# A change to a kernel

A Trainium2 kernel in Tile. Each change is traced through the code before it is run; then its result is given, and at the end why.

## The inputs

From the reference program:

~~~python
D_MODEL = 1024
BATCH = 1
SEQ = 512
DEPTH = 2
DEC_BATCH = 1
DEC_SEQ = 256
PAST_LEN = 128
GRID_W = 64
HEAD_DIM = 64
NA_HEADS = 8
NA_WIDTH = NA_HEADS * HEAD_DIM
NA_WIN_H_MAX = 8
NA_WIN_W = 16
GQA_Q_HEADS = 8
GQA_KV_HEADS = 2
GQA_Q_WIDTH = GQA_Q_HEADS * HEAD_DIM
GQA_KV_WIDTH = GQA_KV_HEADS * HEAD_DIM
ROPE_AXIS_DIM = HEAD_DIM // 2
ROPE_THETA = 10000.0
Q_BLOCK = 128
EPS = 1e-6
IN_SPLITS = (NA_WIDTH, NA_WIDTH, NA_WIDTH, NA_WIDTH,
             GQA_Q_WIDTH, GQA_KV_WIDTH, GQA_KV_WIDTH, GQA_Q_WIDTH,
             D_MODEL, D_MODEL)
D_IN = sum(IN_SPLITS)
kernel_name = "hybrid_natten_gqa_axial_encoder"
_drawn_inputs = setup_inputs
def setup_inputs(seed: int = 0) -> dict:
    key = jax.random.key(seed)
    ks = jax.random.split(key, 16)
    f32 = jnp.float32
    d = D_MODEL
    nrm = lambda k, shape: jax.random.normal(k, shape, dtype=f32)
    return {
        "x_prompt": nrm(ks[0], (BATCH, SEQ, d)),
        "x_sample": nrm(ks[1], (DEC_BATCH, DEC_SEQ, d)),
        "c_prompt": nrm(ks[2], (BATCH, d)),
        "c_sample": nrm(ks[3], (DEC_BATCH, d)),
        "norm_g": 1.0 + 0.02 * nrm(ks[4], (DEPTH, d)),
        "w_ada": nrm(ks[5], (DEPTH, d, 3 * d)) * (0.5 * d ** -0.5),
        "b_ada": 0.01 * nrm(ks[6], (DEPTH, 3 * d)),
        "w_in": nrm(ks[7], (DEPTH, d, D_IN)) * d ** -0.5,
        "b_gate": 0.01 * nrm(ks[8], (DEPTH, 2 * d)),
        "rpb": 0.02 * nrm(ks[9], (DEPTH, NA_HEADS, 2 * NA_WIN_H_MAX - 1, 2 * NA_WIN_W - 1)),
        "q_norm_g": 1.0 + 0.02 * nrm(ks[10], (DEPTH, HEAD_DIM)),
        "k_norm_g": 1.0 + 0.02 * nrm(ks[11], (DEPTH, HEAD_DIM)),
        "w_pa": nrm(ks[12], (DEPTH, NA_WIDTH, d)) * NA_WIDTH ** -0.5,
        "w_pb": nrm(ks[13], (DEPTH, GQA_Q_WIDTH, d)) * GQA_Q_WIDTH ** -0.5,
        "w_out": nrm(ks[14], (DEPTH, d, d)) * d ** -0.5,
        "final_g": 1.0 + 0.02 * nrm(ks[15], (d,)),
    }
def setup_inputs(seed=0):
    import zlib
    import numpy as np
    out = dict(_drawn_inputs(seed))
    spreads = {}
    factors = {'norm_g': 8.0,
     'b_ada': 8.0,
     'b_gate': 8.0,
     'rpb': 8.0,
     'q_norm_g': 8.0,
     'k_norm_g': 8.0,
     'final_g': 2.847}
    for name, (base, spread) in spreads.items():
        noise = np.random.default_rng([zlib.crc32(name.encode()), seed]).standard_normal(out[name].shape)
        drawn = base * np.exp(spread * noise) if base else spread * noise
        out[name] = __import__('jax').numpy.asarray(drawn.astype(out[name].dtype))
    for name, factor in factors.items():
        out[name] = (out[name] * factor).astype(out[name].dtype)
    return out
~~~

## The kernel

This version passes the check below. Parts that the changes do not touch are left out, as marked.

~~~python
from contextlib import ExitStack
import concourse.bass as bass
import concourse.tile as tile
from concourse import mybir
from concourse._compat import with_exitstack
F32 = mybir.dt.float32
F32R = mybir.dt.float32r
BF16 = mybir.dt.bfloat16
I32 = mybir.dt.int32
AF = mybir.ActivationFunctionType
ALU = mybir.AluOpType
AX = mybir.AxisListType
D = 1024
KC = 8
NP = 512
NS = 256
NT = NP + NS
DEPTH = 2
EPS = 1e-6
NGEN = 24
RPB_LEN = 1184
SC = dict(
# ... lines 23 to 29 stand in the diff
    RQ=31,
    QF=4,
    QT=10,
    QTT=2,
    QS=5,
    QST=13,
    KF=5,
    KT=14,
    SGQ=16,
    RG=83,
    SR0=90,
    SR1=40,
    AHS=3,
    TL=3,
    DP=5,
    DPE=4,
)
SIDE = ((0, 2), (1, 1), (1, 0), (1, 2))
@with_exitstack
def trunk(ctx: ExitStack, tc: tile.TileContext, xT, xq, wst, wad, wsd, vec, gain, trig, mask, eye, rpb, yT):
    nc = tc.nc
    A, V, G, T, S = nc.scalar, nc.vector, nc.gpsimd, nc.tensor, nc.sync
    const = ctx.enter_context(tc.tile_pool(name="const", bufs=1))
    hidp = ctx.enter_context(tc.tile_pool(name="hidp", bufs=1))
    wp = ctx.enter_context(tc.tile_pool(name="wp", bufs=2))
    vp = ctx.enter_context(tc.tile_pool(name="vp", bufs=2))
    genp = ctx.enter_context(tc.tile_pool(name="genp", bufs=1))
    ppool = ctx.enter_context(tc.tile_pool(name="ppool", bufs=4))
    ptp = ctx.enter_context(tc.tile_pool(name="ptp", bufs=2))
    up = ctx.enter_context(tc.tile_pool(name="up", bufs=1))
    bmp = ctx.enter_context(tc.tile_pool(name="bmp", bufs=2))
    smp = ctx.enter_context(tc.tile_pool(name="smp", bufs=6))
    drp = ctx.enter_context(tc.tile_pool(name="drp", bufs=1, space=bass.MemoryType.DRAM))
    ps_acc = ctx.enter_context(tc.tile_pool(name="ps_acc", bufs=3, space=bass.MemoryType.PSUM))
    ps_s = ctx.enter_context(tc.tile_pool(name="ps_s", bufs=2, space=bass.MemoryType.PSUM))
    ps_t = ctx.enter_context(tc.tile_pool(name="ps_t", bufs=2, space=bass.MemoryType.PSUM))
    ps_o = ctx.enter_context(tc.tile_pool(name="ps_o", bufs=1, space=bass.MemoryType.PSUM))
    ident = const.tile([128, 128], F32, name="ident")
    ones = const.tile([128, 128], F32, name="ones")
    masks = const.tile([128, 4, 256], BF16, name="masks")
    vecs = const.tile([128, 120], F32, name="vecs")
    cst = const.tile([128, 128], F32R, name="cst")
    c32 = const.tile([128, 8, 32], F32, name="c32")
    csil = const.tile([128, 3, 16], F32, name="csil")
    ada_t = {}
    for l in range(DEPTH):
        for k in ("a", "shift", "gate"):
            ada_t[l, k] = const.tile([128, 8, 2], F32, name=f"ada_{k}{l}")
    bgh = const.tile([128, 32], F32, name="bgh")
    bhalf = const.tile([128, 16], F32, name="bhalf")
    sel = const.tile([128, 4], F32, name="sel")
    eps = const.tile([128, 1], F32, name="eps")
    scrap = const.tile([128, 1], F32, name="scrap")
    onehot = const.tile([128, 19], F32R, name="onehot")
    def v_c():
        return vecs[:, 0:16]
    def v_ng(l):
        return vecs[:, 16 + 8 * l:24 + 8 * l]
    def v_bada(l, s):
        o = 32 + 24 * l + 8 * s
        return vecs[:, o:o + 8]
    v_fg = vecs[:, 112:120]
    def pitch(ap):
        return ap.ap[0]
    def mm(out, lhsT, rhs, start, stop):
        T.matmul(out=out, lhsT=lhsT, rhs=rhs, start=start, stop=stop, skip_group_check=True)
    free = [f"g{i}" for i in range(NGEN)]
    owner = {}
    def galloc(shape, dtype, name):
        tag = free.pop(0)
        t = genp.tile(shape, dtype, tag=tag, name=name)
        owner[id(t)] = (tag, t)
        return t
    def gfree(t):
        tag, _ = owner.pop(id(t))
        free.append(tag)
    step_no = [0]
    later = {}
    slots = []
    credit = [0.0]
# ... lines 110 to 117 left out
        for fn in later.pop(step_no[0], []):
            fn()
    def slot_one():
        for fn in slots.pop(0):
# ... lines 122 to 144 left out
        for fn in side.pop(0):
# ... lines 146 to 171 left out
    def split_one(now=True):
        low_all()
        if done_split[0] >= len(splits):
            return
        name, k = splits[done_split[0]]
        i = done_split[0]
        w_load(i + 1)
        hi = wp.tile([128, 1024], F32R, tag="whi", name="whi", bufs=4)
        lo = wp.tile([128, 1024], F32R, tag="wlo", name="wlo", bufs=4)
        wts.setdefault(name, []).append((hi, lo))
        r = raws.pop(i)
        A.activation(out=hi, in_=r, func=AF.Copy)
        done_split[0] += 1
        def low():
            key = f"{name[0]}{name[2] if len(name) > 2 else ''}{k}"
            eng = G if key in SC["PW"] and (name[1] or name[0] != "va") else V
            eng.tensor_sub(out=lo, in0=r, in1=hi.bitcast(F32))
            if i > 1:
                w_load(i + 3)
        lows.append(low)
        if now:
            low_all()
    lows = []
    def low_all():
        while lows:
            lows.pop(0)()
    def need_split(name):
        a, n = chunk_of[name]
        while done_split[0] < a + n:
            split_one()
        low_all()
    def need_unit(name, k):
        while done_split[0] <= chunk_of[name][0] + k:
            split_one()
        low_all()
# ... lines 207 to 209 left out
    def ahead(name):
        a, n = chunk_of[name]
        nxt = a + n
        if done_split[0] <= nxt + 1 and done_split[0] >= nxt and nxt < len(splits):
            nm = splits[nxt][0]
            nn = chunk_of[nm][1]
            if done_split[0] < nxt + nn:
                split_one(False)
                defer(2, low_all)
    hid = {}
    RNG = ((0, NP), (NP, NS))
    def hid_t(l, g, k, x, rb, st, own=False):
        n = RNG[g][1]
        t1 = x if own else galloc([128, n], F32, "t1")
        V.scalar_tensor_tensor(out=t1, in0=x, scalar=ada_t[l, "a"][:, k, g:g + 1],
                               in1=rb, op0=ALU.mult, op1=ALU.mult)
        st[k] = t1
    def hid_hi(l, g, k, st):
# ... lines 228 to 230 left out
        A.activation(out=hi, in_=st[k], func=AF.Identity, bias=ada_t[l, "shift"][:, k, g:g + 1])
        hid[g, k] = (hi, lo)
    def hid_lo(l, g, k, st):
        t1 = st.pop(k)
        hi, lo = hid[g, k]
        V.scalar_tensor_tensor(out=lo, in0=t1, scalar=ada_t[l, "shift"][:, k, g:g + 1],
                               in1=hi.bitcast(F32), op0=ALU.add, op1=ALU.subtract)
        if id(t1) in owner:
            gfree(t1)
    def hid_chain(l, g, xs):
        cell = {}
        st = {}
        out = rms_chain(g, cell)
# ... lines 244 to 255 left out
    def out_chain(g, xs):
        cell = {}
        o, n = RNG[g]
        out = rms_chain(g, cell)
        def piece(k):
            y = galloc([128, n], F32, "y")
            V.scalar_tensor_tensor(out=y, in0=xs[g][k], scalar=v_fg[:, k:k + 1],
                                   in1=cell["rb"], op0=ALU.mult, op1=ALU.mult)
# ... lines 264 to 274 left out
    def sumsq_add(k, x, g, late=False, eng=V):
        o, n = RNG[g]
        if k == 0:
            a = galloc([128, n], F32, "ssq")
            ssq[g] = a
            A.activation(out=a, in_=x, func=AF.Square)
        else:
            q = galloc([128, n], F32, "sq")
            A.activation(out=q, in_=x, func=AF.Square)
            def add():
                eng.tensor_add(out=ssq[g], in0=ssq[g], in1=q)
                gfree(q)
            if late:
                defer(1, add)
            else:
                add()
    def newton_parts(x, n):
        y = smp.tile([128, n], F32, tag=f"ny{n}", name="ny", bufs=1)
        a = smp.tile([128, n], F32, tag=f"na{n}", name="na", bufs=1)
        def first():
            V.tensor_scalar(out=y.bitcast(I32), in0=x.bitcast(I32), scalar1=1, scalar2=None,
                            op0=ALU.logical_shift_right)
            V.tensor_scalar(out=y.bitcast(I32), in0=y.bitcast(I32), scalar1=-1, scalar2=0x5F3759DF,
                            op0=ALU.mult, op1=ALU.add)
        def refine():
            V.scalar_tensor_tensor(out=a, in0=y, scalar=-0.5, in1=y, op0=ALU.mult, op1=ALU.mult)
            V.tensor_mul(out=a, in0=a, in1=x)
            V.scalar_tensor_tensor(out=y, in0=a, scalar=1.5, in1=y, op0=ALU.add, op1=ALU.mult)
# ... lines 303 to 305 left out
        for fn in parts:
            fn()
        return y
    def rms_chain(g, cell):
        o, n = RNG[g]
        nt = n // 128
        def a_():
            acc = ssq.pop(g)
            ps = ps_t.tile([128, nt], F32, tag="t", name="ssps")
            for i in range(nt):
                mm(ps[:, i:i + 1], acc[:, 128 * i:128 * i + 128], ones[:, 0:1], i == 0, i == nt - 1)
            gfree(acc)
            cell["ps"] = ps
        def b_():
            ms = smp.tile([128, nt], F32, tag="ms", name="ms")
            V.tensor_scalar(out=ms, in0=cell["ps"], scalar1=1.0 / D, scalar2=EPS, op0=ALU.mult, op1=ALU.add)
            cell["r"] = newton(ms, nt)
        def c_():
            rb = ps_s.tile([128, n], F32, tag="s", name="rb")
            r = cell["r"]
            for i in range(nt):
                mm(rb[:, 128 * i:128 * i + 128], r[:, i:i + 1].to_broadcast([128, 128]), ident, i == 0, i == nt - 1)
            cell["rb"] = rb
        return [[a_], [b_], [], [c_]]
    def ada_fin(l, sec, i, pt, n=2):
# ... lines 331 to 336 left out
        elif sec == 1:
            src = smp.tile([128, n, 2], F32, tag=f"adasum{n}", name="adasum")
            V.tensor_add(out=src, in0=pt, in1=b)
            gg = v_ng(l)[:, sl].unsqueeze(2).to_broadcast([128, n, 2])
            V.scalar_tensor_tensor(out=dst, in0=src, scalar=1.0, in1=gg, op0=ALU.add, op1=ALU.mult)
        else:
            bh = bhalf[:, 8 * l + n * i:8 * l + n * i + n].unsqueeze(2).to_broadcast([128, n, 2])
            V.scalar_tensor_tensor(out=dst, in0=pt, scalar=0.5, in1=bh, op0=ALU.mult, op1=ALU.add)
    def ada_rows(acc):
        rows = smp.tile([128, 256], F32, tag="otmp", name="rows", bufs=1)
        A.activation(out=rows, in_=acc, func=AF.Copy)
# ... lines 348 to 353 left out
    def ada_side(groups, ahead_):
# ... lines 355 to 363 left out
        def add(n, u):
            h, kc = divmod(u, KC)
            r = raw.pop((n, u))
            for g in range(2):
                c = csil[:, 2, 2 * kc + g:2 * kc + g + 1]
                if kc == 0:
                    acc[n, h, g] = galloc([128, 512], F32, "adaacc")
                    V.tensor_scalar(out=acc[n, h, g], in0=r, scalar1=c, scalar2=None, op0=ALU.mult)
                else:
                    V.scalar_tensor_tensor(out=acc[n, h, g], in0=r, scalar=c, in1=acc[n, h, g],
                                           op0=ALU.mult, op1=ALU.add)
        def parts(n, h):
            for g in range(2):
# ... lines 377 to 379 left out
                A.activation(out=hi, in_=a, func=AF.Copy)
# ... lines 381 to 392 left out
        def to_rows(grp):
            rows = smp.tile([128, NP], F32, tag="otmp", name="arows", bufs=1)
            A.activation(out=rows[0:4 * len(grp), :], in_=cell[grp][0:4 * len(grp), :], func=AF.Copy)
# ... lines 396 to 409 left out
        for grp in groups:
            for n in grp:
                for u in range(16):
# ... lines 413 to 415 left out
                    at(k, lambda n=n, u=u: add(n, u))
# ... lines 417 to 456 left out
    def wide_pass(name, groups, evac, alloc, first=True):
        for n, tiles in enumerate(groups):
            cur = {}
            for q in range(4):
                for j, i in enumerate(tiles):
                    def f(q=q, j=j, i=i, n=n, tiles=tiles, cur=cur):
# ... lines 463 to 469 left out
                        if j == len(tiles) - 1:
                            if n == 0 and first and q < 2 and done_split[0] <= chunk_of[name][0] + q + 2:
                                split_one(False)
                                defer(1, low_all)
# ... lines 474 to 477 left out
    def feat_chunk(name, src, nk, evac, ksteps=2, groups=(0, 1), keep=False, sep=False, late=False):
        cur = {}
        per = ksteps
        def mms(out, m, g, k, st):
# ... lines 482 to 488 left out
            ms = slice(128 * m, 128 * m + 128)
            mm(out, hi[:, ms], xh[:, sl], st, False)
            mm(out, hi[:, ms], xl[:, sl], False, False)
            mm(out, lo[:, ms], xh[:, sl], False, k == nk - 1)
# ... lines 493 to 527 left out
    def evac_v(t, acc):
# ... lines 529 to 531 left out
        for i in range(2):
# ... lines 533 to 537 left out
            A.activation(out=hi_o, in_=src, func=AF.Copy)
# ... lines 539 to 557 left out
    def evac_q(Q, hp, src, sl, fold=False, scale=0.125):
# ... lines 559 to 566 left out
        for s, a, b in pieces:
# ... lines 568 to 571 left out
            A.activation(out=h, in_=s, func=AF.Copy, scale=scale)
            defer(1, lambda h=h, lo=lo, s=s: V.scalar_tensor_tensor(
                out=lo, in0=s, scalar=scale, in1=h.bitcast(F32), op0=ALU.mult, op1=ALU.subtract))
    def evac_k(Kh, Kl, hp, src, sl):
# ... lines 576 to 578 left out
        A.activation(out=h, in_=src[p0:p0 + 64], func=AF.Copy)
        A.activation(out=Kh[p1:p1 + 64, sl], in_=src[p0:p0 + 64], func=AF.Copy)
# ... lines 581 to 584 left out
    def evac_o1(hp, op, n):
        p0 = 64 * hp
        p1 = 64 - p0
        tmp = smp.tile([128, NP], F32, tag="otmp", name="otmp", bufs=1)
        A.activation(out=tmp[p0:p0 + 64, 0:n], in_=op[p1:p1 + 64, 0:n], func=AF.Copy, scale=0.5)
        return tmp
    def evac_o2(dst, hp, op, tmp, o, n):
        p0 = 64 * hp
        V.scalar_tensor_tensor(out=dst[p0:p0 + 64, o:o + n], in0=op[p0:p0 + 64, 0:n], scalar=0.5,
                               in1=tmp[p0:p0 + 64, 0:n], op0=ALU.mult, op1=ALU.add)
    def evac_pt1(t):
        h = ptp.tile([128, 2, 256], F32R, tag="pth", name="pth")
        A.activation(out=h, in_=t, func=AF.Copy)
# ... lines 598 to 600 left out
        V.tensor_sub(out=lo, in0=t, in1=h.bitcast(F32))
        return h, lo
    def bm_build(l, h):
# ... lines 604 to 613 left out
        def add(o, mk, u, r):
            G.tensor_tensor(out=o.rearrange("p (c r) -> p c r", r=r), in0=u,
                            in1=mk.rearrange("p (c r) -> p c r", r=r), op=ALU.add)
        add(bm[:, 0, :], masks[:, 0, :], pv(0, 32), 8)
        add(bm[:, 1, 0:128], masks[:, 1, 0:128], pv(8, 16), 8)
        add(bm[:, 1, 128:256], masks[:, 1, 128:256], pv(8, 16), 8)
        add(bm[:, 2, 0:160], masks[:, 2, 0:160], sv(8, 40), 4)
        G.tensor_copy(out=bm[:, 2, 160:256], in_=masks[:, 2, 160:256])
        add(bm[:, 3, 96:256], masks[:, 3, 96:256], sv(0, 40), 4)
        G.tensor_copy(out=bm[:, 3, 0:96], in_=masks[:, 3, 0:96])
        return bm
    def na_slots(l, h, base, Q, Kh, Kl, v4, dst, on_done, first):
# ... lines 626 to 647 left out
        def bias_max(u):
            sp = st.pop(("s", u))
            P = ppool.tile([128, 2, 256], F32, tag="p", name="p")
            ss = smp.tile([128, 8], F32, tag="ss", name="ss")
            bm = st["bm"]
            for j in range(2):
                bi = (1, 0, 0, 0, 2, 3)[2 * u + j]
                V.tensor_tensor_reduce(out=P[:, j, :], in0=sp[:, j, :], in1=bm[:, bi, :], scale=-1.0,
                                       scalar=3e38, op0=ALU.add, op1=ALU.min, accum_out=ss[:, j:j + 1])
            st["p", u] = (P, ss)
        def exps(u):
            P, ss = st["p", u]
            for j in range(2):
                A.activation(out=P[:, j, :], in_=P[:, j, :], func=AF.Exp, scale=-1.0,
                             bias=ss[:, j:j + 1], accum_out=ss[:, 2 + j:3 + j])
        def norm(u):
            P, ss = st["p", u]
            V.reciprocal(out=ss[:, 4:6], in_=ss[:, 2:4])
            if roping[0]:
                for j in range(2):
                    V.tensor_scalar(out=P[:, j, :], in0=P[:, j, :], scalar1=ss[:, 4 + j:5 + j], scalar2=None,
                                    op0=ALU.mult)
# ... lines 670 to 745 left out
    def gqa_slots(base, h, vg, dst, on_done):
# ... lines 747 to 768 left out
        def rowmax(i):
            sp = st["s", i]
            ss = smp.tile([128, 8], F32, tag="ss", name="gss")
# ... lines 772 to 777 left out
        def exps(i):
            sp, ss = st["s", i]
            P = ppool.tile([128, 512], F32, tag="p", name="gp")
            if i < 4:
                A.activation(out=P, in_=sp, func=AF.Exp, bias=ss[:, 0:1], accum_out=ss[:, 2:3])
            else:
                for j in range(2):
                    A.activation(out=P[:, 256 * j:256 * j + 256], in_=sp[:, 256 * j:256 * j + 256], func=AF.Exp,
                                 bias=ss[:, j:j + 1], accum_out=ss[:, 2 + j:3 + j])
            st["p", i] = P
        def norm(i):
            _, ss = st.pop(("s", i))
            P = st["p", i]
            n = 1 if i < 4 else 2
            w = 512 // n
            V.reciprocal(out=ss[:, 4:4 + n], in_=ss[:, 2:2 + n])
            pv_ = P.rearrange("p (a b) -> p a b", a=n)
            G.tensor_mul(out=pv_, in0=pv_, in1=ss[:, 4:4 + n].unsqueeze(2).to_broadcast([128, n, w]))
        def trans(half, w):
            t = ps_t.tile([128, 2, 256], F32, tag="t", name="gtp")
            for q in range(2):
                for j in range(2):
                    if half < 2:
                        b = 2 * w + q
                        src = st["p", 2 * half + j][:, 128 * b:128 * b + 128]
                    else:
                        src = st["p", 4][:, 256 * j + 128 * q:256 * j + 128 * q + 128]
                    T.transpose(t[:, q, 128 * j:128 * j + 128], src, ident)
            st["t", half, w] = t
        def ev(half, w):
            st["pt", half, w] = evac_pt1(st["t", half, w])
        def el(half, w):
            st["pt", half, w] = evac_pt2(st.pop(("t", half, w)), st["pt", half, w])
        def pv(half):
            o = ps_o.tile([128, NP], F32, tag="o", name="go")
            nb = 4 if half < 2 else 2
            n = 0
            for b in range(nb):
                for pt in st["pt", half, b // 2]:
                    mm(o[:, 0:256], vg[:, (b if half < 2 else 4 + b), vi, :], pt[:, b % 2, :], n == 0, n == 2 * nb - 1)
                    n += 1
            st["o", half] = o
        def o1(half):
            st["tmp"] = evac_o1(hp, st["o", half], 256)
        def o2(half):
            evac_o2(dst[h // 2], hp, st.pop(("o", half)), st.pop("tmp"), 256 * half, 256)
        for i, k in enumerate((0, 2, 4, 6, 8)):
            at(k, lambda i=i: scores(i))
            at(k + 1, lambda i=i: rowmax(i))
            at(k + 2, lambda i=i: exps(i))
            at(k + 3, lambda i=i: norm(i))
        at(9, on_done)
        for k, hw in ((7, (0, 0)), (8, (0, 1)), (12, (1, 0)), (13, (1, 1)), (17, (2, 0))):
            at(k, lambda hw=hw: trans(*hw))
            at(k + 1, lambda hw=hw: ev(*hw))
            at(k + 2, lambda hw=hw: el(*hw))
        for k, half in ((12, 0), (17, 1), (21, 2)):
            at(k, lambda half=half: pv(half))
            at(k + 1, lambda half=half: o1(half))
            at(k + 2, lambda half=half: o2(half))
    bms = {}
    roping = [False]
    GQ = []
    GK = []
    slots_abs = []
    def push_slots(upto=None):
        n = len(slots_abs) if upto is None else min(upto, len(slots_abs))
        while pushed[0] < n:
            slots.append(slots_abs[pushed[0]])
            pushed[0] += 1
    pushed = [0]
    order = []
    for l in range(DEPTH):
        order += [("va", l)]
        order += [("pair", l, p) for p in range(4)]
        order += [("qb", l), ("kvb", l)]
        order += [("za", l, 0), ("za", l, 1)]
        for i in range(4):
            order += [("ga", l, i), ("pa", l, i)]
        order += [("zb", l, 0), ("zb", l, 1)]
        for i in range(4):
            order += [("gb", l, i), ("pb", l, i)]
        order += [("wo", l, i) for i in range(4)] + [("wor", l, i) for i in range(2)]
    for nm in order:
        plan_chunk(nm, 1 if nm[0] in ("pa", "pb") else 4 if nm[0] in WIDE else 2)
    assert pos[0] == n_half, (pos[0], n_half)
    todo = list(order)
    def nxt(name):
        assert todo.pop(0) == name, name
    with tc.manual_schedule():
# ... lines 868 to 873 stand in the diff
        G.memset(c32s, 0.0)
# ... lines 875 to 886 stand in the diff
        V.tensor_add(out=sel, in0=sel, in1=ident[:, 64:68])
        V.tensor_add(out=sel, in0=sel, in1=ident[:, 96:100])
        for l in range(DEPTH):
            V.tensor_scalar(out=bhalf[:, 8 * l:8 * l + 8], in0=v_bada(l, 2), scalar1=0.5, scalar2=None, op0=ALU.mult)
        V.tensor_scalar(out=bgh, in0=vecs[:, 80:112], scalar1=0.5, scalar2=None, op0=ALU.mult)
        jobs = []
        def job(eng, dur, deps, fn, rank=0.0, at=0.0):
            jobs.append(dict(eng=eng, dur=dur, deps=list(deps), fn=fn, rank=rank, at=at, n=len(jobs)))
            return len(jobs) - 1
        def run_jobs(lag=0.22):
            done, t_free, queue = {}, dict(PE=0.0, ACT=0.0, DVE=0.0, POOL=0.0), list(jobs)
            out = []
            while queue:
                best = None
                for j in queue:
                    if any(d not in done for d in j["deps"]):
                        continue
                    ready = max([j["at"]] + [done[d] + (0.02 if jobs[d]["eng"] == j["eng"] else lag) for d in j["deps"]])
                    start = max(ready, t_free.get(j["eng"], 0.0))
                    key = (start, j["rank"], j["n"])
                    if best is None or key < best[0]:
                        best = key, j
                (start, _, _), j = best
                done[j["n"]] = start + j["dur"]
                if j["eng"] in t_free:
                    t_free[j["eng"]] = start + j["dur"]
                out.append((start, j["n"], j["fn"]))
                queue.remove(j)
            n0, until = SC["WARM"]
            t = 1.2 + 0.43 * min(n0, 9) + 0.227 * max(n0 - 9, 0)
            for j in sorted((j for j in jobs if j["eng"] == "PE"), key=lambda j: done[j["n"]]):
                start = done[j["n"]] - j["dur"]
                while t + 0.5 < min(start, until):
                    out.append((t, -1, lambda: warm(1)))
                    t += 0.3
                t = max(t, done[j["n"]])
            warm(n0)
            for _, _, fn in sorted(out + plan, key=lambda p: p[:2]):
                fn()
        plan = []
        def load_x(k):
            S.dma_start(out=xs[0][k], in_=xT[128 * k:128 * k + 128, 0:NP])
        dma = [0.0]
        def load(units, fn):
            t = SC["T0"] + SC["U"] * dma[0]
            dma[0] += units
            plan.append((t - SC["LA"], -1, fn))
            return t + SC["U"] * units
        quarter = {}
        def q_load(sec, k):
            raw = galloc([128, 2, 256], F32, "adaraw")
            S.dma_start(out=raw, in_=wad[sec, k])
            quarter[sec, k] = raw
        acc_of = {}
        def q_mul(sec, k):
            i, q = divmod(k, 4)
            if q == 1:
                pool, tag = (ps_s, "s") if sec else (ps_t, "t")
                acc_of[sec, i] = pool.tile([128, 256], F32, tag=tag, name="adap")
            acc = acc_of[sec, i]
            raw = [quarter.pop((sec, k - 1)), quarter.pop((sec, k))]
            for g in range(4):
                mm(acc[32 * g:32 * g + 32, :], c32[:, 2 * q - 2 + g, :], raw[g // 2][:, g % 2, :], q == 1, q == 3)
            for t_ in raw:
                gfree(t_)
        rows_of = {}
        def c_rows(sec, i):
            rows_of[sec, i] = ada_rows(acc_of.pop((sec, i)))
        def c_col(sec, i):
            rows_of[sec, i] = ada_col(rows_of[sec, i])
        def c_fin(sec, i):
            ada_fin(0, sec, i, rows_of.pop((sec, i)))
        jfin, jrow = {}, {}
        last_fin = []
        first_q = []
        def q_plan(sec, i):
            deps = [jrow[sec, i - 1]] if i else []
            for k in range(4 * i, 4 * i + 4):
                t = load(1, lambda k=k: q_load(sec, k))
                if k % 2:
                    m = job("PE", 0.6, deps, lambda k=k: q_mul(sec, k), 0, t)
# ... lines 968 to 970 left out
            jrow[sec, i] = job("ACT", 0.4, [m], lambda: c_rows(sec, i), 0)
            c = job("PE", 0.5, [jrow[sec, i]] + last_fin, lambda: c_col(sec, i), 0)
            jfin[sec, i] = job("DVE", 0.4, [c], lambda: c_fin(sec, i), 0)
            last_fin[:] = [jfin[sec, i]]
        def both(i, ks):
            def fn():
                if ks[0] == (1, 4 * i + 1):
                    acc_of[i] = ps_s.tile([128, 256], F32, tag="s", name="adap")
                for sec, kk in ks:
                    q = kk % 4
                    raw = [quarter.pop((sec, kk - 1)), quarter.pop((sec, kk))]
                    for g in range(4):
                        mm(acc_of[i][32 * g:32 * g + 32, :], (c32 if sec else c32s)[:, 2 * q - 2 + g, :],
                           raw[g // 2][:, g % 2, :], sec == 1 and q == 1, sec == 0 and q == 3)
                    for t_ in raw:
                        gfree(t_)
            return fn
        def q_both(i):
            ts = []
            for sec in (1, 0):
                for kk in range(4 * i, 4 * i + 4):
                    ts.append(load(1, lambda sec=sec, kk=kk: q_load(sec, kk)))
            prev = [jrow[s, i - 1] for s in (1, 0)]
            pieces = [(sec, kk) for sec in (1, 0) for kk in (4 * i + 1, 4 * i + 3)]
            if i == 1:
                m = job("PE", 1.1, prev, both(i, pieces[:2]), 0, ts[3])
                m = job("PE", 1.1, [m], both(i, pieces[2:]), 0, ts[7])
            else:
                m = job("PE", 2.0, prev, both(i, pieces), 0, ts[7])
            cell = {}
            def rows():
                cell["r"] = galloc([128, 256], F32, "rows")
                A.activation(out=cell["r"], in_=acc_of.pop(i), func=AF.Copy)
            def columns():
                cell["t"] = ps_t.tile([128, 2, 4], F32, tag="t", name="adat")
                for m in range(2):
                    mm(cell["t"][:, m, :], cell["r"][:, 128 * m:128 * m + 128], sel, m == 0, m == 1)
                gfree(cell.pop("r"))
            def fins():
                for sec in (1, 0):
                    o = 0 if sec else 2
                    ada_fin(0, sec, i, cell["t"][:, :, o:o + 2])
            jrow[1, i] = jrow[0, i] = job("ACT", 0.4, [m], rows, 0)
            c = job("PE", 0.5, [jrow[1, i]] + last_fin, columns, 0)
            jfin[1, i] = jfin[0, i] = job("DVE", 0.65, [c], fins, 0)
            last_fin[:] = [jfin[0, i]]
        tu = {}
        tx = [load(1, lambda k=k: load_x(k)) for k in range(KC)]
        txs = []
        for i in range(4):
            if i:
                q_both(i)
            else:
                for sec in (1, 0):
                    q_plan(sec, i)
            if i == 3:
                for j in range(3):
                    w = min(3, KC - 3 * j)
                    t = load(w / 2, lambda j=j, w=w: S.dma_start(out=x_s[j][:, 0:w, :], in_=xq[:, 3 * j:3 * j + w, :]))
                    txs += [t] * w
            tu[i] = load(2, lambda i=i: w_load(i + 1))
        load(1, lambda: S.dma_start(out=masks, in_=mask))
        hcell, hst = {}, {}
        sq = {}
        def square(g, k):
            sq[g, k] = galloc([128, RNG[g][1]], F32, "sq")
            A.activation(out=sq[g, k], in_=xs[g][k], func=AF.Square)
        def sq_add(g, k, base, eng):
            eng.tensor_add(out=sq[g, base], in0=sq[g, base], in1=sq[g, k])
            gfree(sq.pop((g, k)))
        def sq_sum(k, first, last):
            if first:
                hcell["ps"] = ps_acc.tile([128, 4], F32, tag="acc", name="ssps")
            for i in range(4):
                mm(hcell["ps"][:, i:i + 1], sq[0, k][:, 128 * i:128 * i + 128], ones[:, 0:1],
                   first and i == 0, last and i == 3)
            gfree(sq.pop((0, k)))
        js = [job("ACT", 0.63, [], lambda k=k: square(0, k), 1, tx[k]) for k in range(KC)]
        ja = js[0]
        for k in range(1, KC - 1):
            ja = job("DVE", 0.85, [ja, js[k]], lambda k=k: sq_add(0, k, 0, V), 1)
        jsum = [job("PE", 0.95, [js[-1]], lambda: sq_sum(KC - 1, True, False), 0)]
        jsum.append(job("PE", 0.95, [ja, jsum[0]], lambda: sq_sum(0, False, True), 0))
# ... lines 1054 to 1066 stand in the diff
            t = job("DVE", 0.74, [jrb, jfin[1, k // 2]], lambda k=k: hid_t(0, 0, k, xs[0][k], hcell["rb"], hst, True), 1 + k)
            h = job("ACT", 0.71, [t, jfin[0, k // 2]], lambda k=k: hid_hi(0, 0, k, hst), 1 + k)
            lo = job("DVE", 0.8, [h], lambda k=k: hid_lo(0, 0, k, hst), 1 + k)
            for h in range(2):
                jva.append(job("PE", 1.42, [lo, jlo[k // 2]] + jva[-1:] + ([jsum[-1]] if not k else []),
                               lambda n=2 * k + h: step(va_steps[n]), 2 + k, 16.0))
        scell, sst = {}, {}
        jadd = []
        for k in range(KC):
            j = job("ACT", 0.36, [], lambda k=k: square(1, k), 12, txs[k])
            if k:
                jadd = [job("DVE", 0.45, [j] + jadd, lambda k=k: sq_add(1, k, 0, V), 12)]
            else:
                jadd = [j]
        def sample_sum():
            ssq[1] = sq.pop((1, 0))
            sums[0][0]()
        sums = [p for p in rms_chain(1, scell) if p]
        j = job("PE", 0.4, jadd + [jfin[0, 3], jfin[1, 3], jva[-6]], sample_sum, 0)
        for (fn,), (eng, dur) in zip(sums[1:], (("DVE", 2.4), ("PE", 0.5))):
            j = job(eng, dur, [j], fn, 9)
        for k in range(KC):
            t = job("DVE", 0.47, [j], lambda k=k: hid_t(0, 1, k, xs[1][k], scell["rb"], sst, True), 12 + k)
            h = job("ACT", 0.5, [t], lambda k=k: hid_hi(0, 1, k, sst), 12 + k)
            job("DVE", 0.48, [h], lambda k=k: hid_lo(0, 1, k, sst), 12 + k)
        junk = ps_acc.tile([128, NP], F32, tag="acc", name="junk")
        bank = {"junk": junk}
        def warm(n):
            for _ in range(int(n)):
                mm(bank["junk"], cst, cst.unsqueeze(1).to_broadcast([128, 4, 128]), True, True)
        run_jobs()
        gfree(c32s)
        xd = None
        for l in range(DEPTH):
            nxt(("va", l))
            if l:
                for n, fn in enumerate(va_prompt(l)):
                    if n in (0, 2):
                        split_one(False)
                        defer(1, low_all)
                    step(fn)
                while chain:
                    for fn in chain.pop(0):
                        fn()
            for t_ in x_s:
                gfree(t_)
            va_sample(l)
            flush_later()
            oa = {}
            slots_abs.clear()
            pushed[0] = 0
            slot_base = 0
            rate[0] = 16 / SC["RN"]
            bms[l, 0] = bm_build(l, 0)
            for p in range(4):
                nxt(("pair", l, p))
                Qs = [galloc([128, NT], F32R, "Q") for _ in range(2)]
                Khs = [galloc([128, NT], F32R, "Kh") for _ in range(2)]
                Kls = [galloc([128, NT], F32R, "Kl") for _ in range(2)]
                def evp(m, g, ps, Qs=Qs, Khs=Khs, Kls=Kls):
                    o, n = RNG[g]
                    def one(hp):
                        if m == 0:
                            evac_q(Qs[hp], hp, ps, slice(o, o + n), fold=g == 0)
                        else:
                            evac_k(Khs[hp], Kls[hp], hp, ps, slice(o, o + n))
                    one(0)
                    if g == 0:
                        defer(1, lambda: one(1))
                    else:
                        one(1)
                feat_chunk(("pair", l, p), hid, KC, evp)
                oa[p] = galloc([128, NT], F32, "oa")
                for hp in range(2):
                    h = 2 * p + hp
                    def dn(hp=hp, Qs=Qs, Khs=Khs, Kls=Kls):
                        gfree(Qs[hp])
                        gfree(Khs[hp])
                        gfree(Kls[hp])
                    na_slots(l, h, slot_base, Qs[hp], Khs[hp], Kls[hp], v4s[h // 4], oa[p], dn, False)
# ... lines 1147 to 1168 left out
            def rope_part(src, tab, r, ss):
                n, nh = src.shape[1], src.shape[2]
                sq = galloc([128, n, nh, 64], F32, "rsq")
                A.activation(out=sq, in_=src, func=AF.Square)
                A.activation(out=r, in_=src, func=AF.Copy)
                def part2():
                    V.tensor_reduce(out=ss, in_=sq, axis=AX.X, op=ALU.add)
# ... lines 1176 to 1186 left out
            def roots_of(ss):
                n, nh = ss.shape[1], ss.shape[2]
                y, parts = newton_parts(ss.rearrange("p t h -> p (t h)"), n * nh)
                V.tensor_scalar(out=ss, in0=ss, scalar1=1.0 / 64, scalar2=EPS, op0=ALU.mult, op1=ALU.add)
# ... lines 1191 to 1209 left out
            qss = smp.tile([128, 6, 8], F32, tag="qss8", name="qss", bufs=1)
# ... lines 1211 to 1251 left out
            kss = smp.tile([128, 6, 2], F32, tag="qss2", name="qss", bufs=1)
            vg = vp.tile([128, 6, 4, 128], F32R, tag="v", name="vg")
            def kv_evac(b, acc):
# ... lines 1255 to 1260 left out
                for e in range(2):
                    hi = bass.AP(base.tensor, base.offset + 192 * e, [pp, [512, 2], [256, 2], [1, 64]])
                    lo = bass.AP(base.tensor, base.offset + 64 + 64 * e, [pp, [512, 2], [256, 2], [1, 64]])
                    A.activation(out=hi, in_=src, func=AF.Copy)
# ... lines 1265 to 1282 left out
            def ktr(g, e):
# ... lines 1284 to 1290 left out
                A.activation(out=hi, in_=t, func=AF.Copy)
# ... lines 1292 to 1298 left out
            def zev(m, o, zt, chunk, ps, g):
# ... lines 1300 to 1305 left out
                A.activation(out=z[:, sl], in_=ps, func=AF.Tanh, scale=0.5)
                def z1():
                    V.scalar_tensor_tensor(out=z[:, sl], in0=z[:, sl], scalar=1.0, in1=ps, op0=ALU.add, op1=ALU.mult)
# ... lines 1309 to 1312 left out
                def z3():
                    if g == 0:
                        oaz[k] = (galloc([128, NT], F32R, "zh"), galloc([128, NT], F32R, "zl"))
                    A.activation(out=oaz[k][0][:, sl], in_=z[:, sl], func=AF.Copy)
# ... lines 1317 to 1323 left out
            def zchunk(kind, o):
                for i in range(2):
                    nxt((kind, l, i))
                    zt = {}
                    feat_chunk((kind, l, i), hid, KC, lambda m, g, ps, zt=zt, i=i: zev(m, o, zt, i, ps, g))
# ... lines 1329 to 1355 left out
            for br, (gk, pk) in enumerate((("ga", "pa"), ("gb", "pb"))):
# ... lines 1357 to 1364 left out
                for i in range(4):
                    nxt((gk, l, i))
                    ths = {}
                    def gev(m, g, ps, i=i, ths=ths, br=br):
# ... lines 1369 to 1372 left out
                        A.activation(out=ths[m][:, c:c + n], in_=ps, func=AF.Tanh, scale=0.5,
                                     bias=bgh[:, bc:bc + 1])
                    feat_chunk((gk, l, i), hid, KC, gev)
                    nxt((pk, l, i))
                    def yev(m, g, ps, i=i, ths=ths, br=br):
# ... lines 1378 to 1381 left out
                        V.scalar_tensor_tensor(out=t[:, sl], in0=t[:, sl], scalar=1.0, in1=ps,
                                               op0=ALU.add, op1=ALU.mult)
# ... lines 1384 to 1390 left out
                        def m2():
# ... lines 1392 to 1406 left out
                            A.activation(out=merged[k][0][:, sl], in_=t[:, sl], func=AF.Copy)
# ... lines 1408 to 1420 left out
            xdn = drp.tile([D, NT], F32, name=f"xd{l}")
# ... lines 1422 to 1433 left out
            def wev(m, g, ps, i):
                c, n = RNG[g]
                k = 2 * i + m
                V.scalar_tensor_tensor(out=xn[g][k], in0=ps, scalar=ada_t[l, "gate"][:, k, g:g + 1],
                                       in1=res[k, g], op0=ALU.mult, op1=ALU.add)
# ... lines 1439 to 1447 left out
            def end_square(n, k):
                q = galloc([128, NS], F32, "sq")
                A.activation(out=q, in_=xn[1][k], func=AF.Square)
                A.activation(out=xn[1][k], in_=xn[1][k], func=AF.Copy, scale=v_fg[:, k:k + 1])
                def add():
# ... lines 1453 to 1458 left out
                else:
                    defer(1, add)
            def end_sum(key):
                if "ps" not in end:
                    end["ps"] = ps_t.tile([128, 2], F32, tag="t", name="ssps")
                q = end.pop(key)
                for i in range(2):
                    mm(end["ps"][:, i:i + 1], q[:, 128 * i:128 * i + 128], ones[:, 0:1],
                       key == "sq" and i == 0, key == KC - 1 and i == 1)
                gfree(q)
            def end_rows():
                ms, y, a = [smp.tile([128, 2], F32, tag=f"end{i}", name=f"end{i}", bufs=1) for i in range(3)]
                A.activation(out=y, in_=end["ps"], func=AF.Sqrt, scale=1.0 / D, bias=eps)
                V.tensor_scalar(out=ms, in0=end["ps"], scalar1=1.0 / D, scalar2=EPS, op0=ALU.mult, op1=ALU.add)
                V.reciprocal(out=y, in_=y)
                V.scalar_tensor_tensor(out=a, in0=y, scalar=-0.5, in1=y, op0=ALU.mult, op1=ALU.mult)
                V.tensor_mul(out=a, in0=a, in1=ms)
                V.scalar_tensor_tensor(out=y, in0=a, scalar=1.5, in1=y, op0=ALU.add, op1=ALU.mult)
# ... lines 1477 to 1480 left out
                A.activation(out=rs, in_=rb, func=AF.Copy)
                for k0, n, eng, queue in ((0, 1, V, S), (1, 1, V, A), (2, 1, V, S), (7, 1, G, A), (3, 2, V, S),
                                          (5, 2, V, A)):
                    yo = galloc([128, n, NS], F32, "y")
                    for k in range(n):
                        eng.tensor_mul(out=yo[:, k, :], in0=xn[1][k0 + k], in1=rs if eng is G else rb)
                    queue.dma_start(out=yT[128 * k0:128 * (k0 + n), NP:NT].rearrange("(a p) n -> p a n", p=128), in_=yo)
                    gfree(yo)
            for i in range(4):
                nxt(("wo", l, i))
                feat_chunk(("wo", l, i), merged, KC, lambda m, g, ps, i=i: wev(m, g, ps, i), groups=(0,),
# ... lines 1492 to 1495 left out
            if l + 1 == DEPTH:
                A.activation(out=scrap, in_=eps, func=AF.Sqrt)
            for i in (2, 3, 0, 1):
# ... lines 1499 to 1501 left out
                feat_chunk(nm, merged, KC, lambda m, g, ps, i=i: wev(m, g, ps, i), groups=(1,), sep=True)
# ... lines 1503 to 1526 left out
def _layout(inputs):
# ... lines 1528 to 1531 left out
    def to_T(x, rows):
        cols = x.shape[0] // rows
        return x.reshape(rows, cols, D).transpose(1, 0, 2).reshape(rows * cols, D).T
# ... lines 1535 to 1617 left out
def kernel(**inputs):
# ... lines 1619 to 1627 left out
    args.append(nc.dram_tensor("out_y", (D, NT), F32, kind="ExternalOutput").ap())
# ... lines 1629 to 1632 left out
    def back(t, rows):
        cols = t.shape[1] // rows
        return np.ascontiguousarray(t.T.reshape(cols, rows, D).transpose(1, 0, 2).reshape(1, rows * cols, D))
    return back(y[:, :NP], 8), back(y[:, NP:], 4)
~~~

## The check

Each version is built for the chip and then run in the instruction-level simulator with its race detector on. The run must end, and the outputs must be finite and agree with the reference within bounds. A version can fail by a data race, a semaphore race, a deadlock, NaN or inf, wrong values, a read of memory that it has not written, or a refusal by the build. The simulator fills memory that was never written with NaN and refuses most reads of bytes that still belong to an earlier tile. Tile gives a tile its slot at its first write; tiles of one tag take their slots in the order in which the code first writes them, while other ready work may be reordered; a deadlock over slots is found when the kernel is built.

## Change 1, to the kernel above

~~~diff
--- before.py
+++ after.py
@@ -23,7 +23,7 @@
     LA=8.4,
     T0=5.7,
     U=0.68,
-    WARM=(40, 22.0),
+    WARM=(34, 22.0),
     PW=("va3",),
     PSH=3,
     RN=11.6,
@@ -868,6 +868,7 @@
         S.dma_start(out=vecs, in_=vec)
         A.dma_start(out=ident, in_=eye)
         V.memset(ones, 1.0)
+        V.memset(eps, EPS)
         V.memset(cst.bitcast(F32), 0.0)
         V.memset(c32, 0.0)
         c32s = galloc([128, 8, 32], F32, "c32s")
@@ -875,12 +876,12 @@
         xs, x_s = x_tiles("x0")
         th, u, cs = csil[:, 0], csil[:, 1], csil[:, 2]
         A.activation(out=th, in_=v_c(), func=AF.Tanh, scale=0.5)
+        A.activation(out=scrap, in_=eps, func=AF.Sqrt)
         V.scalar_tensor_tensor(out=u, in0=th, scalar=1.0, in1=v_c(), op0=ALU.add, op1=ALU.mult)
         V.tensor_scalar(out=cs, in0=u, scalar1=0.5, scalar2=None, op0=ALU.mult)
         csv = cs.rearrange("p (k g) -> p k g", g=2)
         V.tensor_copy(out=c32[:, :, 0:2], in_=csv)
         V.tensor_copy(out=c32s[:, :, 2:4], in_=csv)
-        V.memset(eps, EPS)
         V.memset(onehot.bitcast(F32), 0.0)
         V.tensor_copy(out=onehot[:, 11:12], in_=ones[:, 0:1])
         V.tensor_add(out=sel, in0=ident[:, 0:4], in1=ident[:, 32:36])
@@ -1054,13 +1055,24 @@
         for m in first_q:
             jobs[m]["deps"].append(jsum[-1])
         j = jsum[-1]
-        for (fn,), (eng, dur) in zip([p for p in rms_chain(0, hcell)[1:] if p], (("DVE", 2.4), ("PE", 1.0))):
+        root = [smp.tile([128, 4], F32, tag=f"root{i}", name=f"root{i}", bufs=1) for i in range(3)]
+        hcell["r"] = root[1]
+        def root_a():
+            A.activation(out=root[1], in_=hcell["ps"], func=AF.Sqrt, scale=1.0 / D, bias=eps)
+        def root_v():
+            ms, y, a = root
+            V.tensor_scalar(out=ms, in0=hcell["ps"], scalar1=1.0 / D, scalar2=EPS, op0=ALU.mult, op1=ALU.add)
+            V.reciprocal(out=y, in_=y)
+            V.scalar_tensor_tensor(out=a, in0=y, scalar=-0.5, in1=y, op0=ALU.mult, op1=ALU.mult)
+            V.tensor_mul(out=a, in0=a, in1=ms)
+            V.scalar_tensor_tensor(out=y, in0=a, scalar=1.5, in1=y, op0=ALU.add, op1=ALU.mult)
+        for fn, eng, dur in ((root_a, "ACT", 0.3), (root_v, "DVE", 1.0), (rms_chain(0, hcell)[3][0], "PE", 1.0)):
             j = job(eng, dur, [j], fn, 0)
         jrb = j
         jlo = {}
         for i in range(4):
-            h = job("ACT", 1.05, [], lambda: split_one(False), 1.5 + 2 * i, tu[i])
-            jlo[i] = job("DVE", 1.33, [h], low_all, 1.5 + 2 * i)
+            h = job("ACT", 1.05, [] if i else [jrow[0, 0]], lambda: split_one(False), 1.5 + 2 * i, tu[i])
+            jlo[i] = job("DVE", 1.33, [h] if i else [h, jfin[0, 0]], low_all, 1.5 + 2 * i)
         va_steps = va_prompt(0)
         jva = []
         for k in range(KC):
~~~

### Trace

1. The hunks in order.
 - `WARM=(34, 22.0)`: fewer opening matmuls into `junk` (PSUM pool `ps_acc`, tag "acc").
 - `V.memset(eps, EPS)` moves up, ahead of `cst`; buffer `eps` [128,1].
 - New `A.activation(out=scrap, in_=eps, func=AF.Sqrt)` after the Tanh; `scrap` [128,1].
 - The later `eps` memset is removed.
 - `rms_chain`'s `b_` for group 0 is replaced by `root_a` (ACT) and `root_v` (DVE), over three `smp` tiles [128,4], tags root0 to root2, `bufs=1`. `c_` is taken as `rms_chain(0, hcell)[3][0]`.
 - The first split job gains dependency `jrow[0, 0]`, and its `low_all` job gains `jfin[0, 0]`.

2. WARM. `warm(n)` runs `mm(bank["junk"], cst, ..., True, True)`. Only the count and the model time `t` change. The old t is 1.2 + 3.87 + 31·0.227 = 12.1, the new one 1.2 + 3.87 + 25·0.227 = 10.7. Fillers may now start earlier, in gaps below 22.0. Question: can a filler fall after the first va step and keep the `junk` slot while va tiles need it? A filler after that step needs its end plus 0.5 to be below 22, so a start before 20.08. The earliest start comes out in step 7.

3. `eps`. Its first reader is now the scrap activation, with `root_a` next. The memset precedes both in code, on VectorE, and Tile supplies the cross-engine wait. Moving it up removes no reader, since the final Sqrt sites come much later. All 128 rows are written. Closed.

4. The scrap activation. Input and output are fp32 [128,1] in SBUF, legal on ScalarE. Nothing printed reads `scrap`, and the later write in the last layer is ScalarE again and tracked. The Trainium skill's ScalarE page says a function missing from the active table set gives wrong results without a fault, but that a compiler pass puts a load before every activation that needs one. Tanh before and Sqrt after therefore cost a load, not a value.

5. The root chain. `hcell["r"] = root[1]` is set before `run_jobs`. `rms_chain` returns `[[a_], [b_], [], [c_]]`, so index 3 is `c_`, which reads `cell["r"]` as `r[:, i:i+1]` for i = 0..3 because nt = 512/128 = 4. Shape [128,4] matches. `c_` does not use anything that only `b_` sets except `cell["r"]`.
 Writers:
 - `root_a` writes y = sqrt(ps/1024 + EPS) from `hcell["ps"]`, which `sq_sum` has filled in columns 0..3, with start on the first matmul and stop on the last.
 - `root_v` writes ms, then y = 1/y, a = -0.5·y·y, a = a·ms, y = (a+1.5)·y.
 For ms = 4: y = 0.5, a = -0.125, a·ms = -0.5, y = 1.0·0.5 = 0.5. That is correct. The skill's measured sqrt error is 58 ULP on [1,2); one Newton step squares a relative error of that kind, so the result is close to fp32. The 65536 ULP budget is loose (under 1%), and even that, squared with a factor of 1.5, would be about 1e-4. Values are not endangered.

6. Order and memory in that chain. Who writes root[0] and root[2] before they are read? The `tensor_scalar` and the first `scalar_tensor_tensor` in `root_v`; root[1] is written by `root_a`. The jobs form a chain jsum → root_a → root_v → c_, so emission follows it. ScalarE and VectorE both read the `ps` bank; the PSUM page makes even two concurrent reads a collision, but `root_a` precedes `root_v`, whose bank access Tile serialises within the tensor, and `reciprocal` needs `root_a` anyway. Successive same-engine DVE reads after writes carry Tile's waits. `tensor_scalar` has one PSUM input, which is legal. The three distinct tags have one tile each, so no slot wait can arise. Growth is at most 3·32 = 96 bytes per partition under padding; the total cannot be formed. The old ny4 and na4 tags may still be used by later chains; that does not conflict.

7. Slots and timing. The "s" pool has two slots, and `rb` is held until `hid_t` for k = 7, which needs `jfin[1, 3]`, hence the later accumulators. Does `rb` change place among them? Loads: x ends at 5.7 + 8·0.68 = 11.14; q(1,0) ends at 13.86; q(0,0) at 16.58; `tu[0]` = 17.94; the first four i = 1 quarters end at 20.66. `jsum` ends near 13.4. New rb: 13.4 + 0.22 + 0.3 + 0.22 + 1.0 + 0.22 = 15.4; the old chain gave about 16.2. acc(1,0) is allocated at its k = 1 job, ready at 12.5, or just after `jsum` if it is in `first_q` (that line is left out). Both times are below 15.4, and the next "s" tile comes at 20.66. The sequence acc(1,0), rb, acc i=1 is the same as before. No new slot cycle.
 For step 2: `jrow[0,0]` ends near 17.8, `jfin[0,0]` near 19.1; `hid_hi` for k = 0 waits on that and ends no sooner than 20.0; `hid_lo` ends after 21; the first va step starts past 21.2. That is later than 20.08, so no filler follows it. Closed.

8. Split job dependencies. `jrow[0,0]` and `jfin[0,0]` exist, since `q_plan(0, 0)` ran in the earlier loop. Is there a cycle? `jrow[0,0]` depends on q_mul, which depends at most on loads and `jsum`; `jfin[0,0]` depends on `c_col` and earlier fins. None depends on splits, so `run_jobs` always finds a candidate.
 Could job 1 overtake job 0, as `split_one` works by the counter `done_split[0]`? Job 0 starts near 17.94, job 1 no sooner than `tu[1]` = 24.74. Even if they swapped, unit 0 would be split first by whichever ran, `low_all` flushes every pending low, and the chained va steps wait for `jlo[0]` up to `jlo[k//2]`, so k//2 + 1 splits would be done.
 `split_one` also calls `w_load(i + 1)` and `raws.pop(i)`; the body of `w_load` is left out, but the order of those calls does not change.

9. Late binding. `job(eng, dur, [j], fn, 0)` stores the function object, and `root` is not rebound before `run_jobs` in the printed lines. `jrb = j` still names the `c_` job that `hid_t` depends on.

10. Weighing. No fault was found. The riskiest new access is `c_` reading root[1]; it closes on `hcell["r"] = root[1]` together with the job chain over `root_a, root_v` and index `[3][0]`. The remaining risk is left-out code around slots and the small space growth. The forecast is a pass.

Verdict before the run: it passes the check (chance of passing: 86 in 100).

### Result

The version passed the check.

## Why change 1 passed

A near version read memory that it had not written, or went out of bounds:

~~~text
RuntimeError: Attempt to read data for sbuf tensor eps_115 (id: 22) accessed memory that's uninitialized
~~~

From that version to this one:

~~~diff
--- before.py
+++ after.py
@@ -24,5 +24,5 @@
     T0=5.7,
     U=0.68,
-    WARM=(35, 22.0),
+    WARM=(34, 22.0),
     PW=("va3",),
     PSH=3,
@@ -869,4 +869,5 @@
         A.dma_start(out=ident, in_=eye)
         V.memset(ones, 1.0)
+        V.memset(eps, EPS)
         V.memset(cst.bitcast(F32), 0.0)
         V.memset(c32, 0.0)
@@ -882,5 +883,4 @@
         V.tensor_copy(out=c32[:, :, 0:2], in_=csv)
         V.tensor_copy(out=c32s[:, :, 2:4], in_=csv)
-        V.memset(eps, EPS)
         V.memset(onehot.bitcast(F32), 0.0)
         V.tensor_copy(out=onehot[:, 11:12], in_=ones[:, 0:1])
@@ -1072,6 +1072,6 @@
         jlo = {}
         for i in range(4):
-            h = job("ACT", 1.05, [], lambda: split_one(False), 1.5 + 2 * i, tu[i])
-            jlo[i] = job("DVE", 1.33, [h], low_all, 1.5 + 2 * i)
+            h = job("ACT", 1.05, [] if i else [jrow[0, 0]], lambda: split_one(False), 1.5 + 2 * i, tu[i])
+            jlo[i] = job("DVE", 1.33, [h] if i else [h, jfin[0, 0]], low_all, 1.5 + 2 * i)
         va_steps = va_prompt(0)
         jva = []
~~~

The place most easily broken is the new early read `A.activation(out=scrap, in_=eps, func=AF.Sqrt)`. It stands after the Tanh, ahead of the spot where `eps` used to be set. It holds because `V.memset(eps, EPS)` now follows `V.memset(ones, 1.0)`, so the write precedes the read in code. Tile builds its read-after-write dependency from that order and supplies the ScalarE wait on VectorE.

The near version already had this activation but kept the memset after the `c32s` copy. A read traced before its write gets no wait on it; the write only has to follow the read. The run stopped with `eps_115` uninitialized. The message names the tensor, not the reader; the scrap activation is the likely one, since the other printed readers come later in code. The deciding rule comes from the code's order, Tile's dependency tracking and the message.

The other new access, `c_` reading `root[1]`, holds through `hcell["r"] = root[1]` and the jobs chained by `[j]` from `root_a` through `root_v`. The near diff leaves those lines alone.

On a chip. No chip run of this version is shown, and a pass in the simulator leaves that open.

The trace in hindsight. The forecast was right. Step 3 decided it: memset before both early readers.

Step 7 is false in "`jsum` ends near 13.4". The six adds end at 7.91 + 5·0.87 + 0.85 = 13.11, so the second `sq_sum` starts no sooner than 13.33 and ends no sooner than 14.28. Its "15.4" for `rb` is then 16.24 at the earliest, and "about 16.2" for the old chain is 17.12. The order before 20.66 survives, as does the lower bound on the first va step. Step 7's 17.8 and 19.1 and step 8's "Job 0 starts near 17.94" are too early for the same reason: by the printed lines `c_` holds PE from about 16.24 to 17.24, so the last `q_mul` of (0, 0), ready at 16.58, waits behind it, and `jrow[0,0]` ends no sooner than about 18.4.

The `first_q` lines, the body of `w_load` and the space total rest on left-out code. The pass settles, for the simulator, the doubts over slots and space.

To carry over. When a change adds an earlier read of a constant tile, check that the tile's memset stands above that read in the code, because Tile orders accesses as they are traced and a later memset does not serve an earlier reader.
